# A change to a kernel

A Trainium2 kernel in raw Bass. Each change is traced through the code before it is run; then its result is given, and at the end why.

## The inputs

From the reference program:

~~~python
D_MODEL = 1024
BATCH = 1
SEQ = 512
DEPTH = 2
EPS = 1e-6
D_FF = 4 * D_MODEL
N_EVEN = (DEPTH + 1) // 2
N_ODD = DEPTH // 2
CHUNK = 128
BLOCK_Q = 128
REL_BUCKETS = 32
REL_MAX_DIST = 128
N_BIAS_HEADS = 8
SSD_D_INNER = D_MODEL
SSD_HEAD_DIM = 64
SSD_HEADS = SSD_D_INNER // SSD_HEAD_DIM
SSD_GROUPS = 4
SSD_STATE = 128
SSD_CONV = 4
SSD_CONV_CH = SSD_D_INNER + 2 * SSD_GROUPS * SSD_STATE
DIFF_HEADS = N_BIAS_HEADS
DIFF_HEAD_DIM = D_MODEL // (2 * DIFF_HEADS)
DIFF_QK = DIFF_HEADS * 2 * DIFF_HEAD_DIM
DIFF_V = DIFF_HEADS * 2 * DIFF_HEAD_DIM
EVEN_SPLITS = (SSD_D_INNER, SSD_CONV_CH, SSD_HEADS, DIFF_QK, DIFF_QK, DIFF_V)
EVEN_IN = sum(EVEN_SPLITS)
EVEN_MIX = SSD_D_INNER + DIFF_V
RET_HEADS = 4
RET_QK_DIM = 128
RET_V_DIM = 256
ROPE_BASE = 10000.0
SWA_HEADS = N_BIAS_HEADS
SWA_KV_HEADS = 2
SWA_HEAD_DIM = 64
WINDOW = 128
ODD_IN = sum(ODD_SPLITS)
ODD_MIX = RET_HEADS * RET_V_DIM + SWA_HEADS * SWA_HEAD_DIM
HEAD_DIM = 64
N_GDN = 6
N_NSA = 6
N_NSA_KV = 2
def setup_inputs(seed=0):
    out = dict(first_inputs(seed))
    for name, value in second_inputs(seed + 1).items():
        if name != "x":
            out[name + "_2"] = value
    return out
def setup_inputs(seed=0):
    import zlib
    import numpy as np
    out = dict(_drawn_inputs(seed))
    spreads = {}
    factors = {'e_conv_b': 5.192,
     'e_D': 8.0,
     'o_sinks': 8.0,
     'ln_mix_2': 6.505,
     'gdn_norm_2': 23.199,
     'nsa_pe_k_2': 8.0,
     'nsa_norm_2': 64.0,
     'sb_norm_2': 64.0,
     'ln_ffn_2': 8.0,
     'ln_ple_2': 64.0,
     'ple_norm_2': 184.601,
     'ln_final_2': 170.0,
     'nsa_pe_v_2': 8.0}
    for name, (base, spread) in spreads.items():
        noise = np.random.default_rng([zlib.crc32(name.encode()), seed]).standard_normal(out[name].shape)
        drawn = base * np.exp(spread * noise) if base else spread * noise
        out[name] = jnp.asarray(drawn.astype(out[name].dtype))
    for name, factor in factors.items():
        out[name] = (out[name] * factor).astype(out[name].dtype)
    return out
~~~

## The kernel

This version passes the check below. Parts that the changes do not touch are left out, as marked.

~~~python
from contextlib import ExitStack, contextmanager
import numpy as np
import concourse.bass as bass
from concourse import mybir
P = 128
F32 = mybir.dt.float32
F32R = mybir.dt.float32r
I32 = mybir.dt.int32
ACT = mybir.ActivationFunctionType
ALU = mybir.AluOpType
AX = mybir.AxisListType.X
D = 1024
DT = D // P
S = 512
TC = S // P
EPS = 1e-6
NEG = -1e30
COLS = 512
SLOTS = 2
DEEP = 4
# ... lines 21 to 37 left out
    for order, (program, begin, length) in enumerate(threads):
# ... lines 39 to 41 left out
        share = next(first[4], None)
# ... lines 43 to 68 left out
    def sbuf(self, name, shape):
        return self.stack.enter_context(self.k.sbuf(name, shape))
    def psum(self, name, shape):
        return self.stack.enter_context(self.k.psum(name, shape))
    def semaphores(self, lane, names):
        made = [self.stack.enter_context(self.nc.semaphore(f"{lane}_{name}")) for name in names.split()]
        self.held += made
        return made
# ... lines 77 to 144 left out
        self.at = {}
# ... lines 146 to 148 left out
    def sbuf(self, name, shape, dtype=F32):
        return self.nc.sbuf_tensor(self.unique(name), shape, dtype)
# ... lines 151 to 156 left out
def bias_window(rows, head, heads, at, width, n=S + P):
# ... lines 158 to 169 left out
    at = 2 * D
    vec_rows = scratch[:, at:at + 3 * P].rearrange("p (g n) -> p g n", g=3)
    at = 3 * D + S
    tab = scratch[0:REL_BUCKETS, at:at + HEADS + S]
    values, near = scratch[0:HEADS, at + 2 * S:at + 3 * S + P], scratch[0:HEADS, 6 * D:6 * D + BAND + P]
    at = 5 * D + S
# ... lines 176 to 180 left out
    rows = [
        (0, 0, 64, a["norm_gains"].rearrange("l n (f p) -> (l n f) p", p=P)),
        (0, 64, 64, a["e_conv_w"].rearrange("a t (f p) -> (a t f) p", p=P)),
        (1, 0, 96, a["mod_b"].rearrange("l s (f p) -> (l s f) p", p=P)),
        (1, 96, 16, a["e_conv_b"].rearrange("a (f p) -> (a f) p", p=P)),
        (1, 112, 8, a["e_ssd_norm"].rearrange("a (f p) -> (a f) p", p=P)),
# ... lines 187 to 229 left out
                nc.tensor.transpose(banks[:, 7, g * P:g * P + n], vec_rows[0:n, g, :], k.at["ident"][0:n, 0:n]).then_inc(vec_turned, 1)
# ... lines 231 to 235 left out
                    last = nc.tensor.transpose(banks[:, f % 6, c * P:(c + 1) * P], x_rows[:, c, f * P:(f + 1) * P], k.at["ident"])
# ... lines 237 to 305 left out
def modulation_lane(k, r, lane, name, a, blocks, ring, acc, time_of, taken):
    nc = k.nc
    w = modulation_rows(a)
    U, B, CHUNKS = ring.shape[1], acc.shape[1], len(blocks) * DT
# ... lines 310 to 344 left out
        for (s, part), wait in zip(blocks, done):
# ... lines 346 to 354 left out
    (scaled, hi_done, h_ready) = r.semaphores(name, "scaled hi_done h_ready")
# ... lines 356 to 423 left out
def inverse_root(k, act, out, log, total, scale, log_done, nth=1):
    nc = k.nc
    nc.scalar.activation(log, total, ACT.Ln, bias=k.at["eps"][0:log.shape[0], :], scale=scale).then_inc(log_done, 1)
    act.wait_ge(log_done, nth)
    return nc.scalar.activation(out, log, ACT.Exp, scale=-0.5)
def copy_out(nc, engine, dst, src, scale=None):
    if engine == "act":
        return nc.scalar.activation(dst, src, ACT.Copy, scale=1.0 if scale is None else scale)
# ... lines 432 to 440 left out
    (squared, stat_done, log_done, rstd_done, scaled, hi_done, h_ready) = r.semaphores(
        "input", "squared stat_done log_done rstd_done scaled hi_done h_ready")
# ... lines 443 to 482 left out
    def __init__(self, kind, load, at, width, out, chunks=(), scale=None, tile=0, func=None, moving=None, ready=(), each=()):
        self.kind, self.load, self.at, self.width, self.out = kind, load, at, width, out
        self.chunks, self.scale, self.tile, self.func, self.moving, self.ready, self.each = chunks, scale, tile, func, moving, ready, each
# ... lines 486 to 500 left out
     rows_out, feat_out) = r.semaphores(
# ... lines 502 to 508 left out
        at = part % HELD * P
# ... lines 510 to 516 left out
        before = items[users[part - HELD][-1]]
# ... lines 518 to 529 left out
    def leave(engine, m):
        item = items[m]
        if item.kind == "sums":
            step = nc.vector.tensor_tensor(item.out, view(m), item.scale, ALU.add)
        elif item.func is not None:
            step = nc.scalar.activation(item.out, view(m), item.func)
        else:
            step = copy_out(nc, engine, item.out, view(m), item.scale)
        return step.then_inc(freed[m % 2], 1)
# ... lines 539 to 647 left out
    dt, dt_a, eacs, to_end, total = (decays[:, i, :] for i in range(5))
    v, mag, u, w1, corr, neg = (tmp[:, i, :] for i in range(6))
    (rows_in, turn_done, step, neg_a, d_copied, exp_done, log_done, exact_done, dt_done, sum_done, steps_ready) = r.semaphores(
        "steps", "rows_in turn_done step neg_a d_copied exp_done log_done exact_done dt_done sum_done steps_ready")
# ... lines 652 to 664 left out
            last = nc.tensor.transpose(stat[:, c * H:(c + 1) * H], dt_t[0:H, c * P:(c + 1) * P], k.at["ident"][0:H, 0:H])
# ... lines 666 to 678 left out
        nc.scalar.activation(u, mag, ACT.Exp, scale=-1.0).then_inc(exp_done, 1)
# ... lines 680 to 720 left out
    dt, dt_a, eacs, to_end, total = (decays[:, i, :] for i in range(5))
    x_rows, x_dt, x_end, y, state = (scratch[:, i * N:(i + 1) * N].rearrange("p (h d) -> p h d", h=H) for i in range(5))
    at = 5 * N
# ... lines 724 to 768 left out
                last = nc.tensor.transpose(two(0)[:, f * P:(f + 1) * P], xbc[:, f, here(c)], k.at["ident"])
            last.then_inc(x_turned, 1)
            for g in range(G):
                last = nc.tensor.transpose(banks[:, 2, g * P:(g + 1) * P], xbc[:, DT + g, here(c)], k.at["ident"])
# ... lines 773 to 782 left out
                nc.tensor.matmul(banks[:, 4 + g % 2, :], k.at["after"], steps[:, g % 2, :, :], start=True, stop=True).then_inc(seg_done, 1)
# ... lines 784 to 812 left out
                last = nc.tensor.transpose(two(0)[:, f * P:(f + 1) * P], y[:, 2 * f:2 * f + 2, :].rearrange("p h d -> p (h d)"), k.at["ident"])
# ... lines 814 to 898 left out
BAND = 2 * P
# ... lines 900 to 906 left out
def diff_lane(k, r, lane, qT, kT, v_rows, v_ready, neg_lam, out_gain, mixT, banks, bias_kept, BEGIN, UNIT):
    nc = k.nc
    UNITS, DEEP_D = HEADS * TC, 3
    probs, attn_t = r.sbuf("diff_probs", [P, DEEP_D, 2, S]), r.sbuf("attn_t", [P, 2, S])
    bias = r.sbuf("diff_bias", [P, 2, S])
    neg_max, sums, weight = (r.sbuf(name, [P, DEEP_D, 2]) for name in ("diff_max", "diff_sums", "diff_weight"))
    sq, rstd = r.sbuf("diff_sq", [P, S]), r.sbuf("diff_rstd", [P, S])
    logits, turned, out_ps, stat = banks[:, 0:2, :], banks[:, 2, :], banks[:, 3:5, :], banks[:, 5, :]
# ... lines 915 to 920 left out
        h, qb = divmod(n, TC)
# ... lines 922 to 962 left out
                    last = nc.tensor.transpose(turned[:, b * P:(b + 1) * P], probs[:, n % DEEP_D, 0, b * P:(b + 1) * P], k.at["ident"])
# ... lines 964 to 1011 left out
    def _(act):
        steps = []
        for n in range(UNITS):
            h, qb, _, at = unit(n)
# ... lines 1016 to 1018 left out
        for time, what, n in in_time(steps):
# ... lines 1020 to 1030 left out
            elif what == "exp":
                _, _, keys, _ = unit(n)
                p = n % DEEP_D
                for m in range(2):
                    act.wait_ge(shifted, 2 * n + m + 1)
                    nc.scalar.activation(probs[:, p, m, 0:keys], probs[:, p, m, 0:keys], ACT.Exp, scale=-1.0, bias=neg_max[:, p, m:m + 1],
                                         accum_out=sums[:, p, m:m + 1]).then_inc(exp_done, 1)
# ... lines 1038 to 1047 left out
    def __init__(self, kind, source, tiles, width=COLS, rows=False, evac=None, moving=None, ready=None, pieces=1, gap=0.0, after=None, conv=None, owner=None):
        self.kind, self.source, self.tiles, self.width, self.rows = kind, source, tiles, width, rows
        self.evac, self.moving, self.ready, self.pieces, self.gap, self.after, self.conv = evac, moving, ready, pieces, gap, after, conv
# ... lines 1051 to 1076 left out
        at = begin
        before = 0
# ... lines 1079 to 1094 left out
        before = self.holder(n, q)
# ... lines 1096 to 1098 left out
def weights_lane(ch, lane):
# ... lines 1100 to 1102 left out
    def _(sp):
        for n, b in enumerate(blocks):
# ... lines 1105 to 1113 left out
            width = whole.shape[2] // b.pieces
# ... lines 1115 to 1137 left out
def up_lane(ch, lane, name, numbers, first_set, finish_dst=None, owner=None, hooks={}):
# ... lines 1139 to 1168 left out
    def _(pe):
        for i, b in enumerate(blocks):
            for q in range(b.quarters):
                hi, lo = b.held(ch.w_hi, q), b.held(ch.w_lo, q)
                for j in range(b.js):
# ... lines 1174 to 1181 left out
                    if j == 0 and q == b.quarters - 1 and i in hooks:
                        for wait in blocks[i - 1].leaves:
                            pe.wait_ge(*wait)
                        for n, item in enumerate(hooks[i]):
                            for wait in item.ready:
                                pe.wait_ge(*wait)
                            for c in range(DT):
                                total = nc.tensor.matmul(out[:, 4 - 4 * b.set, n * DT + c:n * DT + c + 1], item.moving[:, c * P:(c + 1) * P],
# ... lines 1190 to 1234 left out
    def _(dve):
        for i, b in enumerate(blocks):
            for j in range(b.js):
# ... lines 1238 to 1249 left out
                mine, ps = acc[:, b.nth % 2, j, :], bank(b, j)
# ... lines 1251 to 1317 left out
def residual_lane(ch, lane, name, last, y_done, temp, post=None, partial=None):
# ... lines 1319 to 1382 left out
    def _(pe):
        for f in range(DT):
            yield y_end(f) + 2.0
            pe.wait_ge(squared, f + 1)
            total = nc.tensor.matmul(out[:, 0, :], k.at["ones"], temp[:, f, :], start=(f == 0), stop=(f == DT - 1))
        total.then_inc(stat_done, 1)
    return ready, [built_time(f) + (2.2 if f in on_pool else 1.9) for f in range(DT)]
def chain_norm_lane(ch, lane, name, added, times, temp, stat, gain, shift=None):
    k, nc = ch.k, ch.k.nc
    T1 = times[-1] + 2.4
    (squared, stat_done, log_done, rstd_done, scaled, hi_done, h_ready) = ch.r.semaphores(
        name, "squared stat_done log_done rstd_done scaled hi_done h_ready")
# ... lines 1395 to 1412 left out
    def _(pe):
        for f in range(DT):
            yield times[f] + 1.1
            pe.wait_ge(squared, f + 1)
            total = nc.tensor.matmul(stat, k.at["ones"], temp[:, f, :], start=(f == 0), stop=(f == DT - 1))
# ... lines 1418 to 1438 left out
def even_mixer(k, a, tiles):
# ... lines 1440 to 1442 left out
    with k.sbuf("lam_cols", [P, 2]) as lam_cols, nc.semaphore("bias_kept") as bias_kept:
# ... lines 1444 to 1450 left out
def even_scan(k, a, xbc, qT, kT, scratch):
    nc = k.nc
    w = a["e_w_in"][0]
    with Region(k) as r:
# ... lines 1455 to 1463 left out
        BEGIN, PACE = 7.5, 4.1
        blocks = [(0, 2), (1, 0), (1, 1), (1, 2), (2, 0), (2, 1)]
        taken = []
        sums = modulation_lane(k, r, r.lane(0.0, 1.0), "mod", a, blocks, mod_ring, mod_acc, lambda n: 14.0 + PACE * n, taken)
# ... lines 1468 to 1477 left out
        at, placed = BEGIN, []
# ... lines 1479 to 1519 left out
        items, at = values + outs, 6.0
# ... lines 1521 to 1592 left out
def retention_lane(k, r, lane, qkT, v_rows, gT, table, table_in, gammas, rotated, banks, BEGIN, ROUND):
# ... lines 1594 to 1601 left out
    score_ps, turned, out_ps, new_ps = (banks[:, b, :] for b in range(4))
    (score_done, scored, xi_done, turn_done, kz_done, out_done, out_left, new_done, state_done, squared, stat_done, log_done, rstd_done,
     normed, gated) = r.semaphores(
# ... lines 1605 to 1629 left out
                    last = nc.tensor.transpose(turned[:, h * P:(h + 1) * P], qkT[:, H + h, here(c)], k.at["ident"])
# ... lines 1631 to 1736 left out
def window_lane(k, r, lane, a, sqT, k_dup, v_rows, mix, cos_done, banks, BEGIN, ROUND):
# ... lines 1738 to 1741 left out
    probs, probs_t = r.sbuf("probs", [P, 2, 2, TC, BAND]), r.sbuf("probs_t", [P, 2, 2, BAND])
    neg_max, gap, sums = (r.sbuf(name, [P, 2, 2, TC]) for name in ("neg_max", "sink_gap", "sums"))
    logits, turned, out_ps = banks[:, 0:2, 0:BAND], banks[:, 2, :].rearrange("p (u n) -> p u n", u=2), banks[:, 3, :]
    (first_in, band_in, sinks_in, sinks_turned, logit_done, shifted, max_done, gap_done, sink_done, exp_done, sum_done, recip_done, scaled, turn_done,
     turn_out, pv_done, left_done) = r.semaphores(
# ... lines 1747 to 1780 left out
                        last = nc.tensor.transpose(turned[:, u, b * P:(b + 1) * P], probs[:, i % 2, u, s, b * P:(b + 1) * P], k.at["ident"])
# ... lines 1782 to 1880 left out
def up_source(w, cols, width=COLS):
# ... lines 1882 to 1930 left out
def even_tail(k, a, tiles, kv_dup, sv_turned, sv_rows):
# ... lines 1932 to 1934 left out
    qkT, rows, gT, sqT = tiles[:, 0:DT, :], tiles[:, DT:2 * DT, :].rearrange("p f n -> p (f n)").rearrange("p (c n) -> p c n", c=TC), \
        tiles[:, 2 * DT:3 * DT, :], tiles[:, 28:32, :]
    def feat(dst, at, scale=None):
# ... lines 1938 to 1941 left out
        for at in (0, 64):
# ... lines 1943 to 1945 left out
    with Region(k) as r:
# ... lines 1947 to 1949 left out
        def up(col, evac, rows=False, width=COLS, gap=0.0, owner=None):
# ... lines 1951 to 1968 left out
        sub_blocks, taken = [(2, 2), (3, 0), (3, 1), (3, 2)], []
        sums = modulation_lane(k, r, r.lane(0.0, 1.0), "mod", a, sub_blocks, mod_ring, mod_acc,
# ... lines 1971 to 1996 left out
                turn = nc.tensor.transpose(ch.out[:, 3, c * P:(c + 1) * P], sv_turned[:, c * P:(c + 1) * P], k.at["ident"])
# ... lines 1998 to 2022 left out
N_GDN, N_NSA, N_SB, HD = 6, 6, 4, 64
GDN_T, NSA_T, SB_T = N_GDN // 2, N_NSA // 2, N_SB // 2
# ... lines 2025 to 2033 left out
def vector_rows(a, l):
    rows = [
# ... lines 2036 to 2046 left out
    for at, name in ((V_GN, "gdn_norm_2"), (V_NN, "nsa_norm_2"), (V_SN, "sb_norm_2")):
# ... lines 2048 to 2050 left out
def fetch_vectors_lane(k, r, lane, a, l, BEGIN):
    nc = k.nc
    rows = vector_rows(a, l)
    rows_in, = r.semaphores("next_vectors", "rows_in")
    @lane.sync
    def _(sp):
        for n, (g, at, count, col, width, src) in enumerate(rows):
            yield BEGIN + 2.0 * n
            sp.dma_start(k.vec_rows[at:at + count, g, col:col + width], src).then_inc(rows_in, 16)
    @lane.tensor
    def _(pe):
        yield BEGIN + 120.0
        pe.wait_ge(rows_in, 16 * len(rows))
def turn_vectors_lane(k, r, lane, bank):
    nc = k.nc
    used = (V_FCONV, 88, 44)
    vec_turned, vec_out = r.semaphores("vectors", "vec_turned vec_out")
# ... lines 2068 to 2086 left out
def rotary_tables_lane(k, r, lane, a, BEGIN):
# ... lines 2088 to 2098 left out
    (pos_in, step, sin_done, cos_done, signed, kept) = r.semaphores("angles", "pos_in step sin_done cos_done signed kept")
# ... lines 2100 to 2153 left out
def compress_lane(k, r, lane, a, l, k2, v2, w1, pairs_of, kc_dup, vc_rows, bank):
# ... lines 2155 to 2158 left out
    (k_in, v_in, w2_in, shifted, hid_done, pe_out, act_done, out_done, kv_out) = r.semaphores(
# ... lines 2160 to 2166 left out
    def _(sp):
        yield 0.5
        for i, name, landed in ((0, "k", k_in), (1, "v", v_in)):
            rows = layer_of(a[f"nsa_cmp_{name}_w1_2"], l).rearrange("(m p) c -> p m c", p=P)
            sp.dma_start(w1[:, i, :, :], rows).then_inc(landed, 16)
# ... lines 2172 to 2174 left out
    def _(pool):
        yield 0.0
        for i, (x, pe_at) in enumerate(((k2, V_PEK), (v2, V_PEV))):
            if i:
                pool.wait_ge(shifted, 5)
            for g in range(G):
                nc.gpsimd.tensor_copy(pairs_of[0:HD, i, g * S:(g + 1) * S], x[g][0:HD, :]).then_inc(shifted, 1)
                nc.gpsimd.tensor_copy(pairs_of[HD:P, i, g * S:(g + 1) * S - 1], x[1 - g][HD:P, 1:S]).then_inc(shifted, 1)
            pool.wait_ge(shifted, 5 * i + 4)
            nc.gpsimd.tensor_copy(pairs_of[:, i, G * S:G * S + 2 * M:2], k.vec2[:, pe_at:pe_at + M]).then_inc(shifted, 1)
    @lane.tensor
    def _(pe):
        for i, landed in ((0, k_in), (1, v_in)):
            for m in range(M):
                yield 9.0 + 6.0 * i + 0.35 * m
                if m == 0:
                    pe.wait_ge(landed, 16)
                    pe.wait_ge(shifted, 5 * i + 5)
# ... lines 2193 to 2221 left out
def compressed_lane(k, r, lane, nq, kc_dup, vc_rows, gates, bank, kv_out, mixT):
    nc = k.nc
    T, UNITS = NSA_T, NSA_T * 2 * TC
    cmp_p, cmp_col = r.sbuf("cmp_p", [P, UNITS, N_CMP]), r.sbuf("cmp_col", [P, 2, UNITS])
    cmp_t = r.sbuf("cmp_t", [P, 2 * TC, P])
    (score_done, masked, max_done, shifted, exp_done, kept, sum_done, floored, recip_done, gated, scaled, turn_done, turn_out, pv_done, pv_out) = r.semaphores(
        "compressed", "score_done masked max_done shifted exp_done kept sum_done floored recip_done gated scaled turn_done turn_out pv_done pv_out")
# ... lines 2229 to 2232 left out
    def _(pe):
        for u in range(2):
# ... lines 2235 to 2240 left out
            for t in range(T):
                g = (2 * t + u) // 3
                for qb in range(TC):
                    to = (t * TC + qb) * N_CMP
                    last = nc.tensor.matmul(bank[:, to:to + N_CMP], nq[at, t, qb * P:(qb + 1) * P], kc_dup[at, g * N_CMP:(g + 1) * N_CMP],
                                            start=True, stop=True)
            last.then_inc(score_done, 1)
        for t in range(T):
            for u in range(2):
                yield 53.0 + 7.5 * t + 2.5 * u
                if t == u == 0:
                    pe.wait_ge(scaled, 1)
# ... lines 2253 to 2255 left out
                else:
                    pe.wait_ge(turn_out, 2 * t + 1)
                for c in range(TC):
                    last = nc.tensor.transpose(bank[0:N_CMP, c * P:(c + 1) * P], cmp_p[:, (2 * t + u) * TC + c, :], k.at["ident"])
                last.then_inc(turn_done, 1)
            yield 53.0 + 7.5 * t + 5.0
            pe.wait_ge(turn_out, 2 * t + 2)
# ... lines 2263 to 2266 left out
            last.then_inc(pv_done, 1)
    @lane.vector
    def _(dve):
# ... lines 2270 to 2280 left out
        nc.vector.tensor_tensor(cmp_p[:, :, :], cmp_p[:, :, :], by_unit(col), ALU.subtract).then_inc(shifted, 1)
# ... lines 2282 to 2294 left out
        nc.vector.reciprocal(col2, col2).then_inc(recip_done, 1)
        yield 48.5
        dve.wait_ge(recip_done, 1)
        nc.vector.tensor_tensor(col.rearrange("p (g c) -> p g c", c=TC), col2.rearrange("p (g c) -> p g c", c=TC),
                                gates[:, :, 0:N_NSA].rearrange("p c h -> p h c"), ALU.mult).then_inc(gated, 1)
        yield 49.0
        dve.wait_ge(gated, 1)
        nc.vector.tensor_tensor(cmp_p[:, :, :], cmp_p[:, :, :], by_unit(col), ALU.mult).then_inc(scaled, 1)
    @lane.scalar
    def _(act):
        yield 42.0
        act.wait_ge(shifted, 1)
        nc.scalar.activation(cmp_p[:, :, :], cmp_p[:, :, :], ACT.Exp).then_inc(exp_done, 1)
        for t in range(T):
            for u in range(2):
                yield 54.4 + 7.5 * t + 2.5 * u
                act.wait_ge(turn_done, 2 * t + u + 1)
                if t:
                    act.wait_ge(pv_done, t)
                nc.scalar.activation(cmp_t[0:N_CMP, u * TC:(u + 1) * TC, :], bank[0:N_CMP, :].rearrange("p (c n) -> p c n", c=TC),
                                     ACT.Copy).then_inc(turn_out, 1)
            yield 54.4 + 7.5 * t + 5.0
            act.wait_ge(pv_done, t + 1)
            nc.scalar.activation(mixT[:, GDN_T + t, :], bank[:, :], ACT.Copy).then_inc(pv_out, 1)
    return pv_out
def sparse_lane(k, r, lane, nq, ks2, kw2, vs_rows, vw_rows, cmp_out, gates, mixT, tile_out):
# ... lines 2321 to 2332 stand in the diff
    COST += [COST[-1] + 2.5, COST[-1] + 4.0]
    def head(t, u):
        return slice(HD * u, HD * u + HD), (2 * t + u) // 3
    def share(p, x=0.0):
        return (COST[p] + x * (COST[p + 1] - COST[p])) / COST[-1]
    def width(p):
        return (pairs[p][1] + 1) * P
    @lane.tensor
    def _(pe):
        def score(p):
            t, qb, m = pairs[p]
            if p:
                pe.wait_ge(shifted, 2 * p)
            for u in range(2):
                at, g = head(t, u)
                keys = (ks2, kw2)[m][int(g != u)]
# ... lines 2349 to 2381 stand in the diff
        def maxima(p):
            for u in range(2):
                n = 2 * p + u
                dve.wait_ge(logit_done, n + 1)
                if n >= DEEP:
# ... lines 2387 to 2428 stand in the diff
            for u in range(2):
                n = 2 * p + u
                yield share(p, 0.4 + 0.2 * u)
                act.wait_ge(turn_done, n + 1)
                if n >= DEEP:
                    act.wait_ge(pv_done, n - DEEP + 1)
                nc.scalar.activation(probs_t[:, n % DEEP, 0:width(p)], turned[:, u, 0:width(p)], ACT.Copy).then_inc(turn_out, 1)
                if p + 1 < len(pairs):
                    yield share(p, 0.45 + 0.2 * u)
                    exps(p + 1, u)
def stick_lane(k, r, lane, sq, sk, sv_rows, mixT, head_out, banks, out_ps, space, items_out, pairs_done, bank_free):
    nc = k.nc
    WIDTH = [S - b * P for b in range(TC)]
    AT = [sum(WIDTH[:b]) for b in range(TC + 1)]
    N = AT[TC]
    z, soft, tmp = (space[:, i * 2 * N:(i + 1) * 2 * N].rearrange("p (u n) -> p u n", u=2) for i in range(3))
    (z_done, z_out, abs_done, exp_done, log_done, soft_done, sum_done, sum_out, weight_done, pv_done) = r.semaphores(
        "stick", "z_done z_out abs_done exp_done log_done soft_done sum_done sum_out weight_done pv_done")
    ROUNDS = N_SB + 0.6
    def share(x):
        return (x + 0.55) / ROUNDS
    def head(n):
        return slice(HD * (n % 2), HD * (n % 2) + HD), n // 2
    @lane.tensor
    def _(pe):
        def score(n):
            at, t = head(n)
            for b in range(TC):
                yield share(n - 0.55 + 0.03 * b)
# ... lines 2458 to 2464 left out
        yield share(-0.56)
# ... lines 2466 to 2468 left out
        for n in range(N_SB):
            at, t = head(n)
            for b in range(TC):
                yield share(n + 0.1 + 0.08 * b)
# ... lines 2473 to 2482 left out
            if n + 1 < N_SB:
                yield from score(n + 1)
            yield share(n + 0.75)
# ... lines 2486 to 2488 left out
            if n >= 2:
                pe.wait_ge(head_out, n - 1)
            for b in range(TC):
                last = nc.tensor.matmul(out_ps[at, b * P:S], sv_rows[:, b, n * HD:(n + 1) * HD], z[:, n % 2, AT[b]:AT[b + 1]],
                                        start=(b == 0), stop=(b == TC - 1))
            last.then_inc(pv_done, 1)
    @lane.vector
    def _(dve):
        def masked(n):
            for b in range(TC):
                yield share(n - 0.55 + 0.03 * b)
                dve.wait_ge(z_done, n * TC + b + 1)
                if n >= 2:
                    dve.wait_ge(pv_done, n - 1)
# ... lines 2503 to 2505 left out
        for n in range(N_SB):
            at, t = head(n)
            yield share(n)
            dve.wait_ge(log_done, n + 1)
            nc.vector.scalar_tensor_tensor(soft[:, n % 2, :], z[:, n % 2, :], 0.0, tmp[:, n % 2, :], ALU.max, ALU.add).then_inc(soft_done, 1)
            for b in range(TC):
                yield share(n + 0.1 + 0.08 * b)
# ... lines 2513 to 2515 left out
            if n + 1 < N_SB:
                yield from masked(n + 1)
            yield share(n + 0.85)
            dve.wait_ge(pv_done, n + 1)
            nc.vector.tensor_copy(mixT[at, GDN_T + NSA_T + t, :], out_ps[at, :]).then_inc(head_out, 1)
    @lane.scalar
    def _(act):
        def logs(n):
# ... lines 2524 to 2532 left out
            nc.scalar.activation(tmp[:, n % 2, :], tmp[:, n % 2, :], ACT.Exp, scale=-1.0).then_inc(exp_done, 1)
            yield share(n - 0.15)
# ... lines 2535 to 2537 left out
        for n in range(N_SB):
            yield share(n + 0.4)
            act.wait_ge(sum_out, n * TC + TC)
            nc.scalar.activation(z[:, n % 2, :], z[:, n % 2, :], ACT.Exp).then_inc(weight_done, 1)
            if n + 1 < N_SB:
                yield from logs(n + 1)
def head_norm_lane(k, r, lane, tiles, total_scale, banks, free_banks, space):
    nc = k.nc
    squares, log_ms, rstd = (space[:, i * 2 * S:(i + 1) * 2 * S].rearrange("p (u n) -> p u n", u=2) for i in range(3))
    gated = [j for j in range(len(tiles)) if tiles[j][2] is not None]
    (gate_done, squared, stat_done, log_done, rstd_done, normed) = r.semaphores(
        "norm", "gate_done squared stat_done log_done rstd_done normed")
    def share(x):
        return x / (len(tiles) + 1)
    @lane.scalar
    def _(act):
        for j, (x, gain, gate, ready) in enumerate(tiles):
            yield share(j)
# ... lines 2556 to 2562 left out
            yield share(j + 0.6)
# ... lines 2564 to 2568 left out
    def _(pe):
        for j in range(len(tiles)):
            yield share(j + 0.3)
# ... lines 2572 to 2578 left out
    def _(dve):
        for j, (x, gain, _, _) in enumerate(tiles):
            yield share(j + 0.9)
# ... lines 2582 to 2584 left out
    def _(pool):
        for j in gated:
            yield share(j + 0.95)
# ... lines 2588 to 2591 left out
def attention_region(k, a, l, tiles, nq, kc2, vc2, ks2, kw2, vs_rows, vw_rows, gates, sq, sk, sv_rows, gz, mixT):
    nc = k.nc
    w = layer_of(a["w_in_2"], l)
    with Region(k) as r:
        tile_out, head_out = r.semaphores("mixed", "tile_out head_out")
        stick_banks, stick_out = r.psum("stick_banks", [P, 2, S]), r.psum("stick_out", [P, S])[:, :]
# ... lines 2598 to 2602 left out
        pairs_of = mixT[:, GDN_T:DT, :].rearrange("p f n -> p (f n)")[:, 0:2 * (2 * S + CMP_LEN)].rearrange("p (i n) -> p i n", i=2)
        kc_dup, vc_rows = r.sbuf("kc_dup", [P, 2 * N_CMP]), r.sbuf("vc_rows", [P, 2, HD])
        ranges = [[(W_SQ + t * P, P)] for t in range(2 * SB_T)] + [[(W_SV + t * P, P)] for t in range(2)]
        items = [Item("feat", j, 0, P, sq[:, j, :], scale=HD ** -0.5) for j in range(SB_T)]
        items += [Item("feat", SB_T + j, 0, P, sk[:, j, :]) for j in range(SB_T)]
        items += [Item("rows", 2 * SB_T, 0, 2 * P, sv_rows[:, c:c + 2, :], (c, c + 1)) for c in (0, 2)]
        at = 4.0
        for item in items:
            if item.kind == "rows" and at < items[3].begin + items[3].length + 1.0:
                at += 3.0
            item.begin, item.length = at, 11.0
            at += item.length
        freed, _, item_done = items_lane(k, r, r.lane(0.0, 1.0), w, ranges, items, None, ring, w_hi, w_lo, stick_banks, quick=True)
        pairs_done, kv_out = compress_lane(k, r, r.lane(0.0, 1.0), a, l, kc2, vc2, w1, pairs_of, kc_dup, vc_rows, stick_out)
        cmp_out = compressed_lane(k, r, r.lane(0.0, 1.0), nq, kc_dup, vc_rows, gates, stick_out, kv_out, mixT)
        sparse = r.lane(2.0, 196.0)
        stick = r.lane(at + 2.0, 82.0)
        norms = r.lane(at + 86.0, 49.0)
        sparse_lane(k, r, sparse, nq, ks2, kw2, vs_rows, vw_rows, cmp_out, gates, mixT, tile_out)
        stick_lane(k, r, stick, sq, sk, sv_rows, mixT, head_out, stick_banks, stick_out, space, [left(freed, 4), left(freed, 5)],
                   (pairs_done, 1), (cmp_out, NSA_T))
        order = list(range(GDN_T)) + [GDN_T + NSA_T + j for j in range(SB_T)] + [GDN_T + j for j in range(NSA_T)]
        gains = [V_GN] * GDN_T + [V_NN] * NSA_T + [V_SN] * SB_T
        gate_done = head_norm_lane(k, r, norms, [
            (mixT[:, j, :], k.vec2[:, gains[j]:gains[j] + 1], gz[:, j, :] if j < GDN_T else None,
             (tile_out, j - GDN_T + 1) if GDN_T <= j < GDN_T + NSA_T else None) for j in order], 1.0 / HD, stick_banks, (head_out, N_SB),
            space)
        ahead = r.lane(60.0, 100.0)
        next_in, = r.semaphores("ahead", "next_in")
        @ahead.sync
        def _(sp):
            yield 0.0
            sp.wait_ge(pairs_done, 1)
            sp.dma_start(first_part_of(tiles), down_source(layer_of(a["w_out_2"], l), 0, 4)(0)).then_inc(next_in, 16)
        @ahead.tensor
        def _(pe):
            yield 1.0
            pe.wait_ge(next_in, 16)
        gate = r.lane(22.5, 1.0)
        @gate.scalar
        def _(act):
            nc.scalar.activation(gz[:, :, :], gz[:, :, :], ACT.Silu).then_inc(gate_done, 1)
            nc.scalar.preload_act_table_set(EXP_LN_SET)
            yield 0.0
def gdn_steps_lane(k, r, early, lane, a, l, ab, g, beta, beta_eg, to_end, gates, rows, tmp, sums, freed):
    nc = k.nc
    H = N_GDN
    n = TC * H
    rate = tmp[:, 3, 0:H]
    (rows_in, step, rate_done, exp_done, log_done, sum_done, eg_done, end_done, beta_done, steps_ready) = r.semaphores(
# ... lines 2653 to 2659 left out
    def _(sp):
        sp.dma_start(rows[:, 0, :], layer_of(a["gdn_dt_bias_2"], l).partition_broadcast(P)).then_inc(rows_in, 16)
        sp.dma_start(rows[:, 1, :], layer_of(a["gdn_a_log_2"], l).partition_broadcast(P)).then_inc(rows_in, 16)
        yield 0.0
    @lane.scalar
    def _(act):
        act.wait_ge(rows_in, 32)
        nc.scalar.activation(rate, rows[:, 1, :], ACT.Exp).then_inc(rate_done, 1)
        yield 0.2
        act.wait_ge(step, 2)
        nc.scalar.activation(mag, mag, ACT.Exp, scale=-1.0).then_inc(exp_done, 1)
# ... lines 2671 to 2674 left out
        nc.scalar.activation(eg, sums[:, 0:n], ACT.Exp).then_inc(eg_done, 1)
        nc.scalar.activation(to_end, sums[:, n:2 * n], ACT.Exp).then_inc(end_done, 1)
        nc.scalar.activation(by_pair(beta), ab[:, :, H:2 * H], ACT.Sigmoid).then_inc(beta_done, 1)
        nc.scalar.activation(gates, ab[:, :, 2 * H:2 * H + 3 * N_NSA], ACT.Sigmoid)
    @lane.vector
    def _(dve):
# ... lines 2681 to 2683 left out
        nc.vector.tensor_tensor(by_pair(v), ab[:, :, 0:H], per_head(rows[:, 0, :]), ALU.add).then_inc(step, 1)
# ... lines 2685 to 2698 left out
    def _(pe):
        yield 0.5
        pe.wait_ge(step, 4)
        nc.tensor.matmul(sums[:, 0:n], k.at["upto_64"], g, start=True, stop=True)
        nc.tensor.matmul(sums[:, n:2 * n], k.at["after_64"], g, start=True, stop=True).then_inc(sum_done, 1)
    return steps_ready
def key_norm_lane(k, r, lane, tiles, silu_done, sq, rstd, stat):
    nc = k.nc
    (squared, stat_done, log_done, rstd_done, normed) = r.semaphores("qk", "squared stat_done log_done rstd_done normed")
    N = len(tiles)
    @lane.vector
    def _(dve):
        for j in range(N + 1):
# ... lines 2712 to 2718 left out
            if j:
                x, scale = tiles[j - 1]
                dve.wait_ge(rstd_done, j)
                nc.vector.scalar_tensor_tensor(x, x, scale, rstd[:, (j - 1) % 2, :], ALU.mult, ALU.mult).then_inc(normed, 1)
# ... lines 2723 to 2740 left out
def delta_lane(k, r, lane, qkv, g, beta, beta_eg, to_end, mixT, scratch, state, banks, steps_ready, normed, silu_done, ROUND):
    nc = k.nc
    H, T, LEVELS = N_GDN, GDN_T, 5
    N = H * HD
    (zeroed, prepared, turn_done, decay_done, exp_done, run_done, rows_done, run_out, masked, tb_done, qrun_done, kk_done, kq_done,
     low_done, low_t_done, attn_done, first_done, inv_done, part_done, y_done, y_out, t_done, uw_done, uw_out, new_done, new_out,
     inter_done, grow_done, state_done, intra_done, inter_out, pass_out) = r.semaphores(
# ... lines 2748 to 2968 left out
    def _(dve):
        for c in TIMES:
# ... lines 2971 to 3019 left out
            for i in range(2):
# ... lines 3021 to 3024 left out
                for b in range(2):
                    mine = u[at, b * half:(b + 1) * half]
# ... lines 3027 to 3041 left out
            for i in range(2):
                mine = mixT[:, 0:T, tokens(c, i)]
# ... lines 3044 to 3090 left out
def second_mixer(k, a, l, tiles, gain):
    nc = k.nc
    mixT, gz, nq, kv, kv_turned = (tiles[:, at:at + n, :] for at, n in ((0, DT), (8, GDN_T), (11, NSA_T), (14, 4), (18, 4)))
    w = layer_of(a["w_in_2"], l)
    with ExitStack() as ctx:
# ... lines 3096 to 3102 left out
        vs_rows, vw_rows, ab = by_token[:, :, 0:P], by_token[:, :, P:2 * P], by_token[:, :, 2 * P:]
        sq, sk, sv_rows = sb("sb_q", [P, SB_T, S]), sb("sb_k", [P, SB_T, S]), sb("sb_v", [P, TC, N_SB * HD])
        cols = sb("gdn_cols", [P, 4, TC * N_GDN])
        gates = sb("nsa_gates", [P, TC, 3 * N_NSA])
# ... lines 3107 to 3125 left out
        with mixing as r:
# ... lines 3127 to 3133 left out
            def scratch(first, count=1):
                width = N_GDN * HD
# ... lines 3136 to 3175 left out
def layer_tail(k, a, l, tiles):
# ... lines 3177 to 3179 left out
    with Region(k) as r:
# ... lines 3181 to 3199 left out
        gates = [Block("up", up_source(w_gate, [t * COLS]), DT, moving=(k.h_hi, k.h_lo), evac=sigmoid(t), gap=0.0 if t else 8.0) for t in range(2)]
# ... lines 3201 to 3217 left out
        opening, total, closing = r.lane(0.0, 1.0), r.lane(0.0, 1.0), r.lane(0.0, 1.0)
# ... lines 3219 to 3297 left out
def output_lane(k, ch, lane, a, tiles, hidden_used, x_done):
# ... lines 3299 to 3302 left out
    parts, total, log, rstd = r.sbuf("out_parts", [P, 2, TC]), r.sbuf("out_sum", [P, TC]), r.sbuf("out_log", [P, TC]), r.sbuf("out_rstd", [P, TC])
# ... lines 3304 to 3415 left out
~~~

## The check

Each version is built for the chip and then run in the instruction-level simulator with its race detector on. The run must end, and the outputs must be finite and agree with the reference within bounds. A version can fail by a data race, a semaphore race, a deadlock, NaN or inf, wrong values, a read of memory that it has not written, or a refusal by the build. The simulator fills memory that was never written with NaN and refuses most reads of bytes that still belong to an earlier tile. The race detector takes semaphore waits and drains, with what follows from them, as order. Queue order serves between TensorE's matmuls and transposes, except in the row-tile case below; on another engine it does not order a compute instruction's write after an earlier compute instruction's read, whatever the distance. It also counts as data races, when nothing orders them, two engines on one PSUM bank and 32-partition quadrant, reads included; two matmuls from different row tiles of one tiling mode into one bank and quadrant; and two Pool instructions in which different Q7 cores both read or both write the same 16 partitions, the cores being counted from each operand's start partition. A wait on an engine's compute instruction covers its earlier compute instructions. Most reads of SBUF or PSUM bytes last written under another tensor's name are refused, padding included.

## Change 1, to the kernel above

~~~diff
--- before.py
+++ after.py
@@ -2321,12 +2321,13 @@
     nc = k.nc
     T = NSA_T
     pairs = [(t, qb, m) for t in range(T) for qb in range(TC) for m in range(2)]
-    PER_TILE = 2 * TC
+    KEPT = 2 * DEEP
     probs, probs_t = r.sbuf("sparse_probs", [P, DEEP, S]), r.sbuf("sparse_probs_t", [P, DEEP, S])
-    neg_max, sums = r.sbuf("sparse_max", [P, DEEP]), r.sbuf("sparse_sums", [P, DEEP])
+    tile_sums = r.sbuf("sparse_tile", [P, 2, S])
+    neg_max, sums, rows = r.sbuf("sparse_max", [P, DEEP]), r.sbuf("sparse_sums", [P, KEPT]), r.sbuf("sparse_rows", [P, 2, P])
     logits, turned, out_ps = r.psum("sparse_logits", [P, 2, S]), r.psum("sparse_turned", [P, 2, S]), r.psum("sparse_out", [P, S])
-    (logit_done, shifted, exp_done, recip_done, gated, scaled, turn_done, turn_out, pv_done) = r.semaphores(
-        "sparse", "logit_done shifted exp_done recip_done gated scaled turn_done turn_out pv_done")
+    (logit_done, shifted, exp_done, recip_done, gated, turn_done, turn_out, pv_done, taken, rows_turned, rows_out) = r.semaphores(
+        "sparse", "logit_done shifted exp_done recip_done gated turn_done turn_out pv_done taken rows_turned rows_out")
     COST = [0.0]
     for t, qb, m in pairs:
         COST.append(COST[-1] + 1.5 + qb)
@@ -2349,33 +2350,39 @@
                 nc.tensor.matmul(logits[:, u, 0:width(p)], nq[at, t, qb * P:(qb + 1) * P], keys[at, 0:width(p)],
                                  start=True, stop=True).then_inc(logit_done, 1)
         score(0)
-        for p in range(len(pairs) + 1):
+        for p in range(len(pairs) + 2):
             yield share(p)
             if p + 1 < len(pairs):
                 score(p + 1)
+            if p >= 2 and pairs[p - 2][2] == 1:
+                yield share(p, 0.15)
+                pe.wait_ge(taken, 2 * (p - 1))
+                nc.tensor.transpose(out_ps[:, P:2 * P], rows[:, (p // 2 - 1) % 2, :], k.at["ident"]).then_inc(rows_turned, 1)
             if p < len(pairs):
                 for u in range(2):
                     n = 2 * p + u
                     yield share(p, 0.25 + 0.1 * u)
-                    pe.wait_ge(scaled, n + 1)
+                    pe.wait_ge(exp_done, n + 1)
                     if p:
                         pe.wait_ge(turn_out, n - 1)
                     for b in range(pairs[p][1] + 1):
                         last = nc.tensor.transpose(turned[:, u, b * P:(b + 1) * P], probs[:, n % DEEP, b * P:(b + 1) * P], k.at["ident"])
                     last.then_inc(turn_done, 1)
-            if p:
+            if 1 <= p <= len(pairs):
                 t, qb, m = pairs[p - 1]
-                if t and (p - 1) % PER_TILE == 0:
-                    yield share(p, 0.45)
-                    pe.wait_ge(tile_out, t)
+                yield share(p, 0.5)
+                if p >= 2:
+                    pe.wait_ge(taken, 2 * (p - 1))
+                if p >= 3:
+                    pe.wait_ge(rows_out, (p - 1) // 2)
                 for u in range(2):
                     n = 2 * (p - 1) + u
-                    at, g = head(t, u)
+                    g = head(t, u)[1]
                     yield share(p, 0.5 + 0.2 * u)
                     pe.wait_ge(turn_out, n + 1)
                     for b in range(qb + 1):
-                        last = nc.tensor.matmul(out_ps[at, qb * P:(qb + 1) * P], (vs_rows, vw_rows)[m][:, b, g * HD:(g + 1) * HD],
-                                                probs_t[:, n % DEEP, b * P:(b + 1) * P], start=(m == 0 and b == 0), stop=(m == 1 and b == qb))
+                        last = nc.tensor.matmul(out_ps[:, u * HD:(u + 1) * HD], probs_t[:, n % DEEP, b * P:(b + 1) * P],
+                                                (vs_rows, vw_rows)[m][:, b, g * HD:(g + 1) * HD], start=(b == 0), stop=(b == qb))
                     last.then_inc(pv_done, 1)
     @lane.vector
     def _(dve):
@@ -2387,42 +2394,64 @@
                     dve.wait_ge(turn_done, n - DEEP + 1)
                 nc.vector.tensor_tensor_reduce(probs[:, n % DEEP, 0:width(p)], logits[:, u, 0:width(p)], k.at["causal_row"][:, S - width(p):S],
                                                -1.0, 3e38, ALU.add, ALU.min, neg_max[:, n % DEEP:n % DEEP + 1]).then_inc(shifted, 1)
-        def normalize(p):
+        def scales(p):
             t, qb, m = pairs[p]
+            at = 2 * p % KEPT
+            gate = (1 + m) * N_NSA + 2 * t
+            dve.wait_ge(exp_done, 2 * p + 2)
+            nc.vector.reciprocal(sums[:, at:at + 2], sums[:, at:at + 2]).then_inc(recip_done, 1)
+            dve.wait_ge(recip_done, p + 1)
+            nc.vector.tensor_tensor(sums[:, at:at + 2], sums[:, at:at + 2], gates[:, qb, gate:gate + 2], ALU.mult).then_inc(gated, 1)
+        def take(p):
+            t, qb, m = pairs[p]
+            dve.wait_ge(gated, p + 1)
+            dve.wait_ge(pv_done, 2 * p + 2)
+            if m == 0 and p >= 4:
+                dve.wait_ge(rows_turned, p // 2 - 1)
+            if m == 1:
+                dve.wait_ge(taken, 2 * p)
             for u in range(2):
-                n = 2 * p + u
-                s, gate = n % DEEP, (1 + m) * N_NSA + 2 * t + u
-                at, total = probs[:, s, 0:width(p)], sums[:, s:s + 1]
-                dve.wait_ge(exp_done, n + 1)
-                nc.vector.reciprocal(total, total).then_inc(recip_done, 1)
-                dve.wait_ge(recip_done, n + 1)
-                nc.vector.tensor_tensor(total, total, gates[:, qb, gate:gate + 1], ALU.mult).then_inc(gated, 1)
-                dve.wait_ge(gated, n + 1)
-                nc.vector.tensor_scalar(at, at, total, None, ALU.mult).then_inc(scaled, 1)
-        def leave(t):
-            dve.wait_ge(cmp_out, t + 1)
-            dve.wait_ge(pv_done, 2 * PER_TILE * (t + 1))
-            nc.vector.tensor_tensor(mixT[:, GDN_T + t, :], mixT[:, GDN_T + t, :], out_ps[:, :], ALU.add).then_inc(tile_out, 1)
+                mine = rows[:, p // 2 % 2, u * HD:(u + 1) * HD]
+                scale = sums[:, (2 * p + u) % KEPT:(2 * p + u) % KEPT + 1]
+                if m == 0:
+                    step = nc.vector.tensor_scalar(mine, out_ps[:, u * HD:(u + 1) * HD], scale, None, ALU.mult)
+                else:
+                    step = nc.vector.scalar_tensor_tensor(mine, out_ps[:, u * HD:(u + 1) * HD], scale, mine, ALU.mult, ALU.add)
+                step.then_inc(taken, 1)
+        def leave(p):
+            t, qb, m = pairs[p]
+            dve.wait_ge(rows_turned, (p + 1) // 2)
+            nc.vector.tensor_copy(tile_sums[:, t % 2, qb * P:(qb + 1) * P], out_ps[:, P:2 * P]).then_inc(rows_out, 1)
+            if qb == TC - 1:
+                dve.wait_ge(cmp_out, t + 1)
+                dve.wait_ge(rows_out, (p + 1) // 2)
+                nc.vector.tensor_tensor(mixT[:, GDN_T + t, :], mixT[:, GDN_T + t, :], tile_sums[:, t % 2, :], ALU.add).then_inc(tile_out, 1)
         maxima(0)
         yield share(0, 0.1)
-        normalize(0)
-        for p in range(len(pairs) + 1):
+        scales(0)
+        for p in range(len(pairs) + 2):
             yield share(p, 0.2)
             if p + 1 < len(pairs):
                 maxima(p + 1)
+            if p >= 2 and pairs[p - 2][2] == 1:
+                yield share(p, 0.3)
+                leave(p - 2)
+            if p + 1 < len(pairs):
                 yield share(p, 0.75)
-                normalize(p + 1)
-            yield share(p, 0.95)
-            if p and p % PER_TILE == 0:
-                leave(p // PER_TILE - 1)
+                scales(p + 1)
+            if 1 <= p <= len(pairs):
+                yield share(p, 0.9)
+                take(p - 1)
     @lane.scalar
     def _(act):
         def exps(p, u):
             n = 2 * p + u
             at = probs[:, n % DEEP, 0:width(p)]
             act.wait_ge(shifted, n + 1)
+            if n >= KEPT:
+                act.wait_ge(taken, n - KEPT + 1)
             nc.scalar.activation(at, at, ACT.Exp, scale=-1.0, bias=neg_max[:, n % DEEP:n % DEEP + 1],
-                                 accum_out=sums[:, n % DEEP:n % DEEP + 1]).then_inc(exp_done, 1)
+                                 accum_out=sums[:, n % KEPT:n % KEPT + 1]).then_inc(exp_done, 1)
         for u in range(2):
             exps(0, u)
         for p in range(len(pairs)):
~~~

### Trace

1. Hunks in order.
- Hunk 1: PER_TILE becomes KEPT = 8. New SBUF: `sparse_tile` [P,2,S] and `sparse_rows` [P,2,P]; `sums` grows from 4 to 8 columns. Semaphore `scaled` goes; `taken`, `rows_turned`, `rows_out` come.
- Hunk 2, PE: the loop grows to len(pairs)+2; there is a transpose of `rows` into `out_ps[:, P:2P]`; turns wait on `exp_done`; PV puts queries on partitions in `out_ps[:, u*64:...]`, one group per unit.
- Hunk 3, DVE: `normalize` and the old `leave` become `scales`, `take` and `leave`. ACT: `exps` waits on `taken`, and `accum_out` uses KEPT slots.

2. Shapes. There are 3*4*2 = 24 pairs, p = 0..25. `COST` has 25 entries plus 2, so `share(25, x)` reads COST[25] and COST[26], the last index. Gate columns reach 12+4+2 = 18, the width of `gates`. `head` still returns `at` for the scores.

3. Is the mathematics right? `probs_t` blocks are [keys, queries] and v blocks [keys, 64], so `matmul(out, probs_t, v)` gives [queries, 64] for head u. The softmax total and gate vary by query, which is now the partition, so a [P,1] scale fits. For m=0 `mine = out*scale`; for m=1 `out*scale + mine`. Transposing [queries, u*64+d] gives the old layout (head u at partitions 64u, queries free). The two branches are scaled before being added. The values agree.

4. Do the groups in one bank damage each other? PV u=0 finishes before u=1 starts on the same queue. The Trainium skill's PSUM page says `first_mm` clears bits and not data, so u=1's start leaves u=0's numbers. Each group restarts at b==0, so bits left by the transpose do not enter a sum. K and M are 128, so no row-tile question arises in `out_ps`.

5. Can PE and DVE meet on the `out_ps` bank?
- p=1: PV(0), no prior access. `take(0)` waits `pv_done` 2.
- p=2: PV(1) waits `taken` 2, so take(0) is done.
- p=3: transpose waits `taken` 4, so take(1) is done; `leave(1)` waits `rows_turned` 1; PV(2) waits `rows_out` 1.
- p=4: PV(3) waits `taken` 6 and `rows_out` 1.
- p=13: transpose waits `taken` 24; PV(12) waits `rows_out` 6, which leave(11) makes.
- p=24: PV(23) waits `taken` 46 and `rows_out` 11, from leave(21).
- p=25: transpose waits `taken` 48; leave(23) waits `rows_turned` 12.
Every change of engine on this bank has a wait. No conflict.

6. `rows` slots. Pairs 0,1 use slot 0 and pairs 2,3 slot 1. At p=3 the transpose reads (3//2-1)%2 = 0, pair 1's slot; at p=5 slot 1. `take(4)` waits `rows_turned` 1, the transpose of slot 0; `take(22)` waits 10, pair 19's, which used slot 9%2 = 1 as pair 22 does (11%2). That transpose waited on `taken`, so older DVE reads and writes of the slot are covered too. The m=1 read-back waits `taken` 2p. Closed by `dve.wait_ge(rows_turned, p // 2 - 1)`.

7. `sums` slots. `scales(p)` takes columns 2p%8 and the next, after `exp_done` 2p+2; the multiplication waits `recip_done` p+1; `take` waits `gated` p+1. ACT unit 8 rewrites column 0 after `taken` 1, unit 47 after `taken` 40, unit 39's take. That take followed the gated write. Ordered, with one incrementing engine per semaphore.

8. `probs` and `neg_max`. DVE no longer rewrites `probs`, so PE needs only `exp_done` n+1, which is what it waits for. `maxima` for unit n waits `turn_done` n-3, the turn of unit n-4; that turn followed its exp, so `neg_max` is free as well. `probs_t` keeps its `pv_done` wait: unit n-4 is freed by count n-3, and the increment is still one per unit.

9. `tile_sums`. Each `leave` writes 128 columns; at qb=3 (p=7) the add waits `rows_out` 4, so all four blocks are visible. For t=2, slot 0 is rewritten by `leave(17)` while the t=0 add had read it on the same engine. Is that write after read ordered by more than the queue? `leave(17)` waits `rows_turned` 9, whose PE transpose waited `taken` 36, an increment by DVE instructions issued after the t=0 add (iteration 9). A wait on those covers the earlier add. Closed.

10. Removed `tile_out` wait on PE: it protected the whole-tile accumulator in `out_ps`. The tile now lives in `tile_sums`, and the bank is protected by `taken` and `rows_out`. `tile_out` still counts 1 to 3 for the norm lane.

11. Deadlock, in the lane's own order within iteration p: scores at 0, transpose .15 needs take(p-2) at p-1's .9; maxima .2 needs the scores; turns .25 and .35 need the previous exps; leave .3 needs the transpose; ACT copies .4 and .6; exps .45 and .65 need `taken` up to pair p-3; PV .5 needs leave(.3) and the copy at .4, PV u=1 at .7 the copy at .6; scales .75; take .9 after PV. Each producer stands earlier than its consumer. At p=0 `scales(0)` needs only the opening exps.

12. Against other lanes. COST ends at 76. Leave(7) falls near 2+196*25.95/76 = 69, after the compressed output of tile 0 at 59.4, so `cmp_out` is earlier. Leave(23) falls near 195.3. Item times give at = 73, norms begin at 159; ACT's wait for `tile_out` 3 stands near 197.1, and the last sparse ACT work near 183, before even the first `tile_out` wait at 186.2. DVE's norm steps at 191.1 (tile 0) and 196.6 (tile 1) depend on tiles already left. No cycle appears in the printed order; the merge code is left out.

13. Operand legality. `scalar_tensor_tensor` has one PSUM input, one SBUF input and a [P,1] SBUF scale; the page on PSUM allows one PSUM tensor input. `tensor_copy` reads PSUM as fp32. PE writes only PSUM. ACT does not touch `out_ps`, and no Pool instruction is added.

14. Space. SBUF grows by 4096 + 1024 + 16 bytes per partition. Several allocations of the region and its callers are left out, so the total cannot be formed. PSUM stays at 2+2+1 banks here plus 3 for the stick lane, 8 in all. Two semaphores are added net; the total in use is not printed.

15. First reads: all 128 columns of `rows` are written by both units before the transpose, and all four blocks of `tile_sums` before the add. No unwritten read.

16. Weighing: no fault found. The riskiest new access is DVE's `leave` reading the bank PE will fill next, closed by `pe.wait_ge(rows_out, (p - 1) // 2)`. The remaining doubt is the unseen SBUF total. The forecast is a pass.

Verdict before the run: it passes the check (chance of passing: 86 in 100).

### Result

The version passed the check. It also gave the right result on a Trainium2 chip.

## Why change 1 passed

A near version failed with a data race:

~~~text
PsumBankConflict: PSUM bank conflict (core 0): DVE READ(sparse_out) and the earlier PE WRITE(sparse_out) both use PSUM bank 7, partitions 0-31, and nothing orders them: the earlier instruction is PE instruction #8672 and engine DVE is only synchronized with PE instructions through #8668.
Prior Instruction I-15870 :  PE Matmult wait:S[sparse_turn_out]>=2 out=[dt.float32@sparse_out_set+64:[[512, 128], [1, 64]]] in=[dt.float32@by_token_set:[[1144, 128], [1, 64]], dt.float32@sparse_probs_t_set+512:[[2048, 128], [1, 128]]] start_tensor_calc=True stop_tensor_calc=True tile_size=(128, 128) tile_position=(0, 0)  update:S[sparse_pv_done]++1
[cut]
~~~

From that version to this one (the hunks that bear on the fault; 4 others are left out):

~~~diff
--- before.py
+++ after.py
@@ -2405,4 +2406,5 @@
             t, qb, m = pairs[p]
             dve.wait_ge(gated, p + 1)
+            dve.wait_ge(pv_done, 2 * p + 2)
             if m == 0 and p >= 4:
                 dve.wait_ge(rows_turned, p // 2 - 1)
@@ -2412,5 +2414,4 @@
                 mine = rows[:, p // 2 % 2, u * HD:(u + 1) * HD]
                 scale = sums[:, (2 * p + u) % KEPT:(2 * p + u) % KEPT + 1]
-                dve.wait_ge(pv_done, 2 * p + u + 1)
                 if m == 0:
                     step = nc.vector.tensor_scalar(mine, out_ps[:, u * HD:(u + 1) * HD], scale, None, ALU.mult)
~~~

The easiest place to break is the bank of `out_ps`, where PE writes two PV groups and a transpose while DVE reads each result. DVE must not read u=0's columns while PE still writes u=1's. The line that prevents it is `dve.wait_ge(pv_done, 2 * p + 2)` at the head of `take`, before its unit loop: both groups have then completed.

The near version waited inside the loop with `dve.wait_ge(pv_done, 2 * p + u + 1)`, so the u=0 read needed only the first group. Its message names a DVE read of `sparse_out` against a PE write at `sparse_out_set+64`, the u=1 columns, updating `sparse_pv_done`, in bank 7. The write's wait, `sparse_turn_out` >= 2, is `n + 1` for n = 1, so it is pair 0's second head. The read is `take(0)` with u=0: the next DVE read of the bank, u=1's, already waits for `pv_done` 2, which covers this write. Disjoint columns do not help: the rule, from the message and the Trainium skill's PSUM page, goes by bank and 32-partition quadrant.

In the other direction, `pe.wait_ge(taken, 2 * (p - 1))` and `pe.wait_ge(rows_out, (p - 1) // 2)` hold PE back until DVE has read.

The trace in hindsight. The forecast was right. Step 5 decided it, by placing a wait at every change of engine on the bank; for p=1 it quotes the full count, `pv_done` 2, though it does not say that a per-head count would collide.

Step 5 is right at "PV(23) waits `taken` 46 and `rows_out` 11, from leave(21)": at p=24 the code gives `taken` 2*(24-1) = 46 and (24-1)//2 = 11, and `leave(21)` gives (21+1)//2 = 11, so that recount stands. Step 6 is right at "pair 19's, which used slot 9%2 = 1": `rows_turned` 10 is indeed pair 19's, and 22//2 = 11 gives slot 1, so this stands too. Step 11 is false at "PV .5 needs leave(.3) and the copy at .4, PV u=1 at .7 the copy at .6": the PV in iteration p is pair p-1's (`n = 2 * (p - 1) + u`), and ACT made that pair's copies in iteration p-1, while the copies at .4 and .6 of iteration p are pair p's. The copies PV needs come earlier than the step says, so its conclusion of no deadlock holds.

Step 12 rested on the left-out merge code, step 14 on an unseen SBUF total; the pass settles both for the simulator.

To carry over. When several matmul groups share a PSUM bank and quadrant with an engine that reads them, check that the reader waits for the last group PE may still be writing there, not just the group whose columns it reads.
